# A change to a kernel

A Trainium2 kernel in Tile. Each change is traced through the code before it is run; then its result is given, and at the end why.

## The inputs

From the reference program:

~~~python
D_MODEL = 2048
BATCH = 1
SEQ = 512
DEPTH = 1
BRANCH_WIDTH = 1024
N_BRANCH = 3
A_HEADS = 8
A_KV_HEADS = 2
A_HEAD_DIM = 128
A_WIDTH = A_HEADS * A_HEAD_DIM
IDX_HEADS = 16
IDX_DIM = 64
TOPK_MAX = 256
IDX_SCALE = (IDX_DIM ** -0.5) * (IDX_HEADS ** -0.5)
A_SCALE = A_HEAD_DIM ** -0.5
B_HEADS = 8
B_Q_RANK = 512
B_KV_RANK = 256
B_NOPE = 128
B_ROPE = 64
B_QK_DIM = B_NOPE + B_ROPE
B_V = 128
B_WIDTH = B_HEADS * B_V
B_SCALE = B_QK_DIM ** -0.5
ROPE_THETA = 10000.0
N_MEM = 256
C_HEADS = 4
C_HEAD_DIM = 256
C_WIDTH = C_HEADS * C_HEAD_DIM
C_SCALE = C_HEAD_DIM ** -0.5
REL_BUCKETS = 32
REL_MAX_DIST = 128
Q_BLOCK = 128
EPS = 1e-6
IN_SIZES = (
    A_WIDTH,
    A_KV_HEADS * A_HEAD_DIM,
    A_KV_HEADS * A_HEAD_DIM,
    A_WIDTH,
    IDX_HEADS * IDX_DIM,
    IDX_DIM,
    IDX_HEADS,
    B_Q_RANK,
    B_KV_RANK,
    B_ROPE,
    B_WIDTH,
    C_WIDTH,
    C_WIDTH,
    N_BRANCH * D_MODEL,
)
IN_WIDTH = int(sum(IN_SIZES))
_drawn_inputs = setup_inputs
def setup_inputs(seed: int = 0) -> dict:
    key = jax.random.key(seed)
    ks = jax.random.split(key, 24)
    f32 = jnp.float32
    def nrm(k, shape, fan_in):
        return jax.random.normal(k, shape, f32) * (fan_in ** -0.5)
    def gain(k, shape):
        return 1.0 + 0.02 * jax.random.normal(k, shape, f32)
    x = jax.random.normal(ks[0], (BATCH, SEQ, D_MODEL), f32)
    mem = jax.random.normal(ks[1], (BATCH, N_MEM, D_MODEL), f32)
    positions = jnp.broadcast_to(jnp.arange(SEQ, dtype=jnp.int32)[None, :], (BATCH, SEQ))
    rel_bias = 0.5 * jax.random.normal(ks[2], (REL_BUCKETS, A_HEADS), f32)
    return {
        "x": x,
        "mem": mem,
        "positions": positions,
        "rel_bias": rel_bias,
        "norm_g": gain(ks[3], (DEPTH, D_MODEL)),
        "mem_norm_g": gain(ks[4], (DEPTH, D_MODEL)),
        "w_in": nrm(ks[5], (DEPTH, D_MODEL, IN_WIDTH), D_MODEL),
        "a_q_norm_g": gain(ks[6], (DEPTH, A_HEAD_DIM)),
        "a_k_norm_g": gain(ks[7], (DEPTH, A_HEAD_DIM)),
        "b_q_lat_norm_g": gain(ks[8], (DEPTH, B_Q_RANK)),
        "b_kv_lat_norm_g": gain(ks[9], (DEPTH, B_KV_RANK)),
        "w_b_uq": nrm(ks[10], (DEPTH, B_Q_RANK, B_HEADS * B_QK_DIM), B_Q_RANK),
        "w_b_ukv": nrm(ks[11], (DEPTH, B_KV_RANK, B_HEADS * (B_NOPE + B_V)), B_KV_RANK),
        "b_q_norm_g": gain(ks[12], (DEPTH, B_QK_DIM)),
        "b_k_norm_g": gain(ks[13], (DEPTH, B_QK_DIM)),
        "w_mem_kv": nrm(ks[14], (DEPTH, D_MODEL, 2 * C_WIDTH), D_MODEL),
        "c_q_norm_g": gain(ks[15], (DEPTH, C_HEAD_DIM)),
        "c_k_norm_g": gain(ks[16], (DEPTH, C_HEAD_DIM)),
        "w_branch": nrm(ks[17], (DEPTH, N_BRANCH, BRANCH_WIDTH, D_MODEL), BRANCH_WIDTH),
        "w_out": nrm(ks[18], (DEPTH, D_MODEL, D_MODEL), D_MODEL),
    }
def setup_inputs(seed=0):
    import zlib
    import numpy as np
    out = dict(_drawn_inputs(seed))
    spreads = {}
    factors = {'norm_g': 8.0,
     'mem_norm_g': 8.0,
     'a_q_norm_g': 8.0,
     'a_k_norm_g': 8.0,
     'b_q_lat_norm_g': 8.0,
     'b_kv_lat_norm_g': 8.0,
     'b_q_norm_g': 8.0,
     'b_k_norm_g': 8.0,
     'c_q_norm_g': 8.0,
     'c_k_norm_g': 8.0}
    for name, (base, spread) in spreads.items():
        noise = np.random.default_rng([zlib.crc32(name.encode()), seed]).standard_normal(out[name].shape)
        drawn = base * np.exp(spread * noise) if base else spread * noise
        out[name] = __import__('jax').numpy.asarray(drawn.astype(out[name].dtype))
    for name, factor in factors.items():
        out[name] = (out[name] * factor).astype(out[name].dtype)
    return out
~~~

## The kernel

This version passes the check below. Parts that the changes do not touch are left out, as marked.

~~~python
import math
from contextlib import ExitStack, contextmanager
import numpy as np
import concourse.bass as bass
import concourse.tile as tile
from concourse import mybir
from concourse._compat import with_exitstack
F32 = mybir.dt.float32
F32R = mybir.dt.float32r
BF = mybir.dt.bfloat16
I32 = mybir.dt.int32
AF = mybir.ActivationFunctionType
OP = mybir.AluOpType
AX = mybir.AxisListType
PSUM = bass.MemoryType.PSUM
DRAM = bass.MemoryType.DRAM
P = 128
T = 512
NT = T // P
D = 2048
KT = D // P
NM = 256
EPS = 1e-6
NEG = -1e30
LOW = -3.0e38
TOPK = 128
AQ, AK, AV, AZ, IQ, IK, IW = 0, 1024, 1280, 1536, 2560, 3584, 3648
BCQ, BCKV, BKPE, BZ = 3664, 4176, 4432, 4496
CQ, CZ, GA = 5520, 6544, 7568
IN_W = 13712
IDX_SCALE = (64 ** -0.5) * (16 ** -0.5)
A_SCALE = 128 ** -0.5
B_SCALE = 192 ** -0.5
C_SCALE = 256 ** -0.5
BUCKET_START = [LOW] + list(range(1, 17)) + [
    math.ceil(16 * 8.0 ** ((b - 16) / 16)) for b in range(17, 32)]
def constants():
    c = np.zeros((P, 33), np.float32)
    c[:, 0] = np.tile(np.asarray(BUCKET_START, np.float32), 4)
    c[:, 1:33] = (10000.0 ** (-np.arange(0, 64, 2) / 64)).astype(np.float32)[None]
    return c
PE = object()
EST = {}
STALL = []
class Engine:
    def __init__(self, plan, eng, kind):
        self._plan, self._eng, self._kind = plan, eng, kind
    def __getattr__(self, name):
        f = getattr(self._eng, name)
        if name == "dma_start":
            q = "q_" + self._kind
            return lambda *a, **k: self._plan.call(f, q, name, a, k)
        if self._kind == "pool":
            return f
        return lambda *a, **k: self._plan.call(f, self._kind, name, a, k)
class Plan:
    def __init__(self):
        self.clock = dict(pe=0.0, act=0.0, dve=0.0, dma=0.0)
        self.wrote, self.read = {}, {}
    @staticmethod
    def _aps(a, k):
        return [x for x in list(a) + list(k.values()) if isinstance(x, bass.AP)]
# ... lines 63 to 126 left out
    def done(name, book, but=None):
        return max((t for k, t in book.get(name, {}).items() if k != but), default=0.0)
    def ready(self, waits, slack, slack_pe):
        t = max([x.next_free() if isinstance(x, Ring) else self.done(x.tensor.name, self.wrote)
                 for x in waits if x is not PE], default=0.0)
        return t + (slack_pe if any(x is PE or isinstance(x, Ring) for x in waits) else slack)
class Slots:
    def __init__(self, plan, pool):
        self.plan, self.pool, self.past = plan, pool, {}
    def free(self, tag, n):
        past = self.past.get(tag, ())
        if len(past) < n:
            return 0.0
        return max(self.plan.done(past[-n], self.plan.read), self.plan.done(past[-n], self.plan.wrote))
    def tile(self, shape, dt, name, tag=None, bufs=1):
        tag = tag or name
        t = self.pool.tile(shape, dt, name=name, tag=tag, bufs=bufs)
        self.plan.read[t.tensor.name] = {"slot": self.free(tag, bufs)}
        self.past.setdefault(tag, []).append(t.tensor.name)
        return t
class Ring(Slots):
    def __init__(self, plan, pool, name, n, hold=False):
        super().__init__(plan, pool)
        self.name, self.n, self.hold, self.held = name, n, hold, set()
    def next_free(self):
        past = self.past.get(self.name, ())
        if len(past) >= self.n and past[-self.n] in self.held:
            return math.inf
        return self.free(self.name, self.n)
    def bank(self, shape):
        t = self.tile(shape, F32, self.name, self.name, self.n)
        if self.hold:
            self.held.add(t.tensor.name)
        return t
    def release(self, t):
        self.held.discard(t.tensor.name)
class Core:
    def __init__(self, nc, plan):
        self._nc = nc
        self.tensor = Engine(plan, nc.tensor, "pe")
        self.vector = Engine(plan, nc.vector, "dve")
        self.scalar = Engine(plan, nc.scalar, "act")
        self.gpsimd = Engine(plan, nc.gpsimd, "pool")
        self.sync = Engine(plan, nc.sync, "sync")
    def __getattr__(self, name):
        return getattr(self._nc, name)
def bc(ap, shape, axis):
    return ap.unsqueeze(axis).to_broadcast(shape)
FL = {}
class Flags(set):
    def __init__(self, plan):
        self.plan = plan
    def add(self, x):
        set.add(self, x)
        FL.setdefault(x, round(self.plan.clock["pe"] / 1e3, 1))
class Kern:
    LOOK = 4
    LOOK2 = 4
    Q0 = 1
    NRAW = 3
    def __init__(self, ctx, tc, A, out, dbg=None):
        self.plan = Plan()
        self.ctx, self.tc, self.nc, self.A, self.out = ctx, tc, Core(tc.nc, self.plan), A, out
        self.dbg = dbg or {}
    @contextmanager
    def slots(self, name, **k):
        with self.tc.tile_pool(name=name, bufs=1, **k) as p:
            yield Slots(self.plan, p)
    def rsqrt(self, pool, y, v, n):
        nc = self.nc
        t = pool.tile([P, n], F32, name="rs_t", tag="rs_t%d" % n, bufs=2)
        ii = pool.tile([P, n], I32, name="rs_i", tag="rs_i%d" % n, bufs=2)
        nc.vector.tensor_scalar(ii, v.bitcast(I32), 1, None, op0=OP.logical_shift_right)
        nc.vector.tensor_scalar(y.bitcast(I32), ii, -1.0, float(0x5F3759DF), op0=OP.mult, op1=OP.add)
        for _ in range(3):
            nc.vector.tensor_tensor(t, y, y, op=OP.mult)
            nc.vector.scalar_tensor_tensor(t, t, -0.5, v, op0=OP.mult, op1=OP.mult)
            nc.vector.scalar_tensor_tensor(y, t, 1.5, y, op0=OP.add, op1=OP.mult)
    def split(self, hi, lo, src, gain=None):
        nc = self.nc
        if gain is None:
            nc.scalar.activation(hi, src, AF.Copy)
            nc.vector.tensor_tensor(lo, src, hi, op=OP.subtract)
        else:
            nc.scalar.activation(hi, src, AF.Copy, scale=gain)
            nc.vector.scalar_tensor_tensor(lo, src, gain, hi, op0=OP.mult, op1=OP.subtract)
    def chunk(self, w, nk, cols, act, mode, nb, evac, need=None):
        self.chunks.append(dict(w=w, nk=nk, cols=cols, act=act, mode=mode, nb=nb, evac=evac, need=need))
    def stream(self):
        nc = self.nc
        mm = nc.tensor.matmul
        units, loads, lidx = [], [], {}
        for ci, c in enumerate(self.chunks):
            for k in range(c["nk"]):
                if k % 2 == 0:
                    loads.append((ci, k))
                lidx[ci, k] = len(loads) - 1
                units.append((ci, k))
        raw, hl = {}, {}
        nload = nsplit = 0
        def load_upto(n):
            nonlocal nload
            while nload < min(n, len(loads)):
                ci, k = loads[nload]
                c = self.chunks[ci]
                r = self.wp.tile([P, 2, 512], F32, name="wraw", tag="wraw", bufs=self.NRAW)
                nc.sync.dma_start(r[:, :, :c["cols"]],
                                  c["w"][k * P:(k + 2) * P, :].rearrange("(k p) c -> p k c", p=P))
                raw[nload] = r
                nload += 1
        def split_upto(n):
            nonlocal nsplit
            while nsplit < min(n, len(units)):
                ci, k = units[nsplit]
                j = lidx[ci, k]
                load_upto(j + self.NRAW)
                w = self.chunks[ci]["cols"]
                h = self.wp.tile([P, 512], F32R, name="whi", tag="whi", bufs=6)
                l = self.wp.tile([P, 512], F32R, name="wlo", tag="wlo", bufs=6)
                self.split(h[:, :w], l[:, :w], raw[j][:, k % 2, :w])
                hl[ci, k] = (h, l)
                nsplit += 1
# ... lines 249 to 252 left out
        for i, (ci, k) in enumerate(units):
            c = self.chunks[ci]
            split_upto(i + 1 + min(self.LOOK if c["nb"] == 4 else self.LOOK2, i))
            need = c["need"](k) if callable(c["need"]) else c["need"]
            while need and need not in self.flags:
                yield "stall"
            if k == 0:
                if c.get("pre"):
                    c["pre"]()
                c["ps"] = [self.pg.bank([P, 512]) for _ in range(c["nb"])]
            wh, wl = hl.pop((ci, k))
            ah, al = c["act"](k)
            s, e = k == 0, k == c["nk"] - 1
            for b in range(c["nb"]):
                p = c["ps"][b]
                if c["mode"] == "tm":
                    n = c["cols"]
                    sl = slice(b * P, (b + 1) * P)
                    mm(p[:, :n], ah[:, sl], wh[:, :n], start=s, stop=False)
                    mm(p[:, :n], ah[:, sl], wl[:, :n], start=False, stop=False)
                    mm(p[:, :n], al[:, sl], wh[:, :n], start=False, stop=e)
                else:
                    m = min(P, c["cols"] - b * P)
                    sl = slice(b * P, b * P + m)
                    mm(p[:m], wh[:, sl], ah, start=s, stop=False)
                    mm(p[:m], wh[:, sl], al, start=False, stop=False)
                    mm(p[:m], wl[:, sl], ah, start=False, stop=e)
                if not (e and b == c["nb"] - 1):
                    yield
            if e:
                c["evac"](c["ps"])
                yield
    SLACK = 0.0
    SLACK_PE = 1000.0
    GAP = 3
    BOOT = 4
    BACKLOG = 3000.0
    def defer(self, fs):
        for f in fs:
            self.later += [f] + [lambda: None] * (self.GAP - 1)
    def run(self, main, threads):
        live = [dict(gen=g, wait=()) for g in threads]
        def when(th):
            w = th["wait"]
            if isinstance(w, str):
                return 0.0 if w in self.flags else None
            return self.plan.ready(w or (), self.SLACK, self.SLACK_PE)
        def step(th):
            try:
                th["wait"] = next(th["gen"])
            except StopIteration:
                live.remove(th)
        def sweep():
            for th in list(live):
                for _ in range(4):
                    c = self.plan.clock
                    t = when(th)
                    if t is None or t > c["pe"] or max(c["dve"], c["act"]) > c["pe"] + self.BACKLOG:
                        break
                    step(th)
                    if th not in live or th["wait"] is None:
                        break
        def force():
            c = [(when(th), i) for i, th in enumerate(live) if when(th) not in (None, math.inf)]
            if self.later:
                self.later.pop(0)()
                return
            assert c, "deadlock"
            t, i = min(c)
            self.plan.clock["pe"] = max(self.plan.clock["pe"], t)
            step(live[i])
# ... lines 324 to 335 left out
    def setup(self):
        nc, A = self.nc, self.A
        cp = self.cp
        self.g_m = cp.tile([P, KT], F32, name="g_m")
        jp = cp.tile([P, P], I32, name="jp")
        nc.gpsimd.iota(jp, pattern=[[1, P]], base=0, channel_multiplier=-1)
        self.ident = cp.tile([P, P], F32, name="ident")
        warm = cp.tile([P, 1], F32, name="warm")
        nc.vector.memset(warm, 0.0)
        nc.scalar.activation(warm, warm, AF.Copy)
        nc.vector.tensor_scalar(self.ident, jp, 0.0, None, op0=OP.is_equal)
        self.identb = cp.tile([P, P], BF, name="identb")
        nc.vector.tensor_scalar(self.identb, jp, 0.0, None, op0=OP.is_equal)
        self.mneg = cp.tile([P, P], F32, name="mneg")
        nc.vector.tensor_scalar(self.mneg, jp, 0.0, NEG, op0=OP.is_gt, op1=OP.mult)
        self.mlow = cp.tile([P, P], F32, name="mlow")
        nc.vector.tensor_scalar(self.mlow, jp, 0.0, LOW, op0=OP.is_gt, op1=OP.mult)
        self.mnegb = cp.tile([P, P], BF, name="mnegb")
        nc.vector.tensor_copy(self.mnegb, self.mneg)
    def small_loads(self):
        nc, A, cp = self.nc, self.A, self.cp
        self.cst = cp.tile([P, 33], F32, name="cst")
        nc.gpsimd.dma_start(self.cst, A["consts"])
        def col(name, src, n):
            t = cp.tile([P, n], F32, name=name)
            nc.gpsimd.dma_start(t, src.rearrange("o (n p) -> p (o n)", p=P),)
            return t
# ... lines 363 to 371 left out
        self.g_bqr = cp.tile([P, 64], F32, name="g_bqr")
        nc.gpsimd.dma_start(self.g_bqr, A["b_q_norm_g"][:, P:].to_broadcast([P, 64]))
        self.g_bkr = cp.tile([P, 64], F32, name="g_bkr")
        nc.gpsimd.dma_start(self.g_bkr, A["b_k_norm_g"][:, P:].to_broadcast([P, 64]))
    def rotary_tables(self, pool):
        nc, A, cp = self.nc, self.A, self.cp
        pos = A["positions"]
        pi = pool.tile([P, NT], I32, name="pos_i")
        nc.gpsimd.dma_start(pi, pos.rearrange("o (n p) -> p (o n)", p=P))
        pf = pool.tile([P, NT], F32, name="pos_f")
        nc.vector.tensor_copy(pf, pi)
        n = NT * 32
        ang = pool.tile([P, NT, 32], F32, name="ang")
        nc.vector.tensor_tensor(ang, bc(pf, [P, NT, 32], 2), bc(self.cst[:, 1:33], [P, NT, 32], 1),
                                op=OP.mult)
        k = pool.tile([P, NT, 32], F32, name="rk")
        kh = pool.tile([P, NT, 32], F32, name="rkh")
        kl = pool.tile([P, NT, 32], F32, name="rkl")
        M = 12582912.0
# ... lines 391 to 393 left out
        nc.vector.tensor_tensor(kl, k, kh, op=OP.subtract)
        two_pi = 2 * math.pi
        c1 = float(np.float32(round(two_pi * 2 ** 9) / 2 ** 9))
# ... lines 397 to 404 left out
        self.sin = cp.tile([P, NT, 32], F32, name="sin")
        self.cos = cp.tile([P, NT, 32], F32, name="cos")
# ... lines 407 to 411 left out
    def sum_squares(self, pool, xs, dst):
        nc = self.nc
        junk = pool.tile([P, 1024], BF, name="junk", tag="junk")
        parts = pool.tile([P, 4], F32, name="parts", tag="parts", bufs=2)
        for i, x in enumerate(xs):
            nc.scalar.activation(junk[:, :x.shape[1]], x, AF.Square, accum_out=parts[:, i:i + 1])
        nc.vector.tensor_reduce(dst, parts[:, :len(xs)], axis=AX.X, op=OP.add)
# ... lines 419 to 422 left out
        def finish():
            k0, pt = prev
            ks = range(k0, k0 + per)
            ps = [pt[:, k - k0].rearrange("p a b -> p (a b)") for k in ks]
            for k, x in zip(ks, ps):
                nc.scalar.activation(hi[:, k], x, AF.Copy, scale=gain[:, k:k + 1])
            for k, x in zip(ks, ps):
                nc.vector.scalar_tensor_tensor(lo[:, k], x, gain[:, k:k + 1], hi[:, k], op0=OP.mult,
                                               op1=OP.subtract)
                self.flags.add("%s%d" % (name, k))
# ... lines 433 to 445 left out
    def mem_thread(self, pool, hi, lo):
# ... lines 447 to 451 left out
        ss = pool.tile([P, 2], F32, name="m_ss")
        v = pool.tile([P, 2], F32, name="m_v")
# ... lines 454 to 458 left out
    def x_thread(self, pool, hi, lo):
# ... lines 460 to 464 left out
        ss = pool.tile([P, NT], F32, name="x_ss")
        rs = pool.tile([P, NT], F32, name="x_rs")
        v = pool.tile([P, NT], F32, name="x_v")
        for t in range(NT):
            xs.append([])
            for q in range(2):
                x = pool.tile([P, 1024], F32, name="px", tag="px", bufs=8)
# ... lines 472 to 487 left out
    def spill_tile(self, key, nb, cols):
        t = self.dp.tile([P, nb, cols], F32, name="sp_" + key)
        self.sp[key] = t
        return t
    def to_dram(self, key, nb, cols, parts=P, scale=None):
        nc = self.nc
        dt = self.spill_tile(key, nb, cols)
        def evac(ps):
            for b in range(nb):
                st = self.wp.tile([P, 512], F32, name="stage", tag="stage", bufs=5)
                src, dst = ps[b][:parts, :cols], st[:parts, :cols]
                sc = 1.0 if scale is None else scale()[:, b:b + 1]
                if b % 2 == 0:
                    nc.scalar.activation(dst, src, AF.Copy, scale=sc)
                elif scale is None:
                    nc.vector.tensor_copy(dst, src)
                else:
                    nc.vector.tensor_scalar(dst, src, sc, None, op0=OP.mult)
                nc.gpsimd.dma_start(dt[:parts, b], dst)
            self.flags.add(key)
        return evac
    def tanh_to_dram(self, key):
        nc = self.nc
        dt = self.spill_tile(key, 4, 512)
        def evac(ps):
            for b in range(4):
                st = self.wp.tile([P, 512], F32, name="stage", tag="stage", bufs=5)
                nc.scalar.activation(st, ps[b], AF.Tanh, scale=0.5)
                nc.gpsimd.dma_start(dt[:, b], st)
            self.flags.add(key)
        return evac
    def latent_thread(self):
        nc = self.nc
        yield "bcq"
        for key, n, gain, (hi, lo) in (("bcq", 512, self.g_bl, self.cqT), ("bckv", 256, self.g_bk, self.ckT)):
            yield key
            raw = self.lp.tile([P, NT, 512], F32, name="lraw", tag="lraw", bufs=1)
            nc.gpsimd.dma_start(raw[:, :, :n], self.sp[key][:, :, :n])
            ss = self.lp.tile([P, NT], F32, name="l_ss", tag="l_ss")
            rs = self.lp.tile([P, NT], F32, name="l_rs", tag="l_rs")
            v = self.lp.tile([P, NT], F32, name="l_v", tag="l_v")
            yield [raw]
            junk = self.lp.tile([P, 512], BF, name="junk", tag="junk")
# ... lines 531 to 544 left out
    def kpe_thread(self):
# ... lines 546 to 548 left out
        raw = pool.tile([P, NT, 64], F32, name="kpe_raw")
        nc.gpsimd.dma_start(raw, self.sp["bckv"][:, :, 256:320])
        self.kpe_ss = pool.tile([P, NT], F32, name="kpe_ss")
        self.kpe = pool.tile([P, NT, 2, 64], F32, name="kpe")
        yield [raw]
        junk = pool.tile([P, 64], BF, name="junk64")
# ... lines 555 to 560 left out
    def rotate(self, pool, dst, src, g):
        nc = self.nc
        x = pool.tile([P, NT, 64], F32, name="ro_x", tag="ro_x")
        a = pool.tile([P, NT, 32], F32, name="ro_a", tag="ro_a")
        b = pool.tile([P, NT, 32], F32, name="ro_b", tag="ro_b")
# ... lines 566 to 573 left out
    def softmax(self, pool, pr, ps, scale, tag):
        nc = self.nc
        st = pool.tile([P, 4], F32, name=tag + "st", tag=tag + "st", bufs=2)
        nc.vector.tensor_reduce(st[:, 0:1], ps, axis=AX.X, op=OP.max, negate=True)
        nc.vector.tensor_tensor(st[:, 1:2], st[:, 0:1], scale, op=OP.mult)
        yield [st]
        nc.scalar.activation(pr, ps, AF.Exp, bias=st[:, 1:2], scale=scale, accum_out=st[:, 2:3])
        yield [st]
        nc.vector.reciprocal(st[:, 3:4], st[:, 2:3])
        nc.vector.tensor_scalar(pr, pr, st[:, 3:4], None, op0=OP.mult)
    def c_thread(self):
        nc = self.nc
        yield "bpool"
        with self.slots("cpool") as pool:
            def load(h):
                c, j = divmod(h, 2)
                sl = slice(j * 256, (j + 1) * 256)
                q = pool.tile([P, NT, 256], F32, name="c_q", tag="c_q")
                k = pool.tile([P, 2, 256], F32, name="c_k", tag="c_k")
                v = pool.tile([P, 2, 256], F32, name="c_v", tag="c_v")
                nc.gpsimd.dma_start(q, self.sp["cq%d" % c][:, :, sl])
                nc.gpsimd.dma_start(k, self.sp["ck%d" % c][:, :, sl])
                nc.gpsimd.dma_start(v, self.sp["cv%d" % c][:, :, sl])
                return q, k, v
            q, k, v = load(0)
            for h in range(4):
                c, j = divmod(h, 2)
                yield [q, k, v]
                ss = pool.tile([P, 6], F32, name="c_ss", tag="c_ss")
                rs = pool.tile([P, 6], F32, name="c_rs", tag="c_rs")
                vv = pool.tile([P, 6], F32, name="c_vv", tag="c_vv")
                junk = pool.tile([P, 256], BF, name="c_junk", tag="c_junk")
# ... lines 606 to 609 left out
                vh = pool.tile([P, 2, 256], F32R, name="c_vh", tag="c_vh")
                vl = pool.tile([P, 2, 256], F32R, name="c_vl", tag="c_vl")
                self.split(vh, vl, v)
                qh = pool.tile([P, 2, 512], F32R, name="c_qh", tag="c_qh")
                ql = pool.tile([P, 2, 512], F32R, name="c_ql", tag="c_ql")
                kh = pool.tile([P, 2, 256], F32R, name="c_kh", tag="c_kh")
                kl = pool.tile([P, 2, 256], F32R, name="c_kl", tag="c_kl")
# ... lines 617 to 639 left out
                for t2 in range(2):
                    pr = pool.tile([P, 2, 256], F32, name="c_pr", tag="c_pr")
                    ph = pool.tile([P, 2, 2, P], F32R, name="c_ph", tag="c_ph")
                    pl = pool.tile([P, 2, 2, P], F32R, name="c_pl", tag="c_pl")
# ... lines 644 to 677 left out
                    o = pool.tile([P, 2, 256], F32, name="c_o", tag="c_o", bufs=1)
# ... lines 679 to 682 left out
    def b_thread(self):
# ... lines 684 to 687 left out
        with self.slots("bpool") as pool:
            self.flags.add("bpool")
            def load(h):
                c, j = divmod(h, 2)
                q = pool.tile([P, NT, 192], F32, name="b_q", tag="b_q")
                kv = pool.tile([P, NT, 256], F32, name="b_kv", tag="b_kv")
                nc.gpsimd.dma_start(q, self.sp["uq%d" % c][:, :, j * 192:(j + 1) * 192])
                nc.gpsimd.dma_start(kv, self.sp["ukv%d" % c][:, :, j * 256:(j + 1) * 256])
                return q, kv
            q, kv = load(0)
            for h in range(8):
                yield [q, kv]
                ss = pool.tile([P, 8], F32, name="b_ss", tag="b_ss")
                rs = pool.tile([P, 8], F32, name="b_rs", tag="b_rs")
                vv = pool.tile([P, 8], F32, name="b_vv", tag="b_vv")
                junk = pool.tile([P, 192], BF, name="b_junk", tag="b_junk")
# ... lines 704 to 708 left out
                vh = pool.tile([P, NT, P], F32R, name="b_vh", tag="b_vh")
                vl = pool.tile([P, NT, P], F32R, name="b_vl", tag="b_vl")
                self.split(vh, vl, kv[:, :, P:])
                qr = pool.tile([P, NT, 64], F32, name="b_qr", tag="b_qr")
                self.rotate(pool, qr, q[:, :, P:], self.g_bqr)
                qh = pool.tile([P, 512], F32R, name="b_qh", tag="b_qh")
                ql = pool.tile([P, 512], F32R, name="b_ql", tag="b_ql")
                kh = pool.tile([P, 512], F32R, name="b_kh", tag="b_kh")
                kl = pool.tile([P, 512], F32R, name="b_kl", tag="b_kl")
                qs = pool.tile([P, 512], F32R, name="b_qs", tag="b_qs")
                rh = pool.tile([P, 512], F32R, name="b_rh", tag="b_rh")
                rl = pool.tile([P, 512], F32R, name="b_rl", tag="b_rl")
                def turn(src, n):
                    pt = self.pb.bank([P, 512])
                    for t in range(NT):
                        nc.tensor.transpose(pt[:n, t * P:(t + 1) * P], src(t), self.ident)
                    return pt
# ... lines 726 to 734 left out
                kr = pool.tile([P, NT, P], F32, name="b_kr", tag="b_kr")
# ... lines 736 to 753 left out
                for tp in (0, 1):
                    ph = pool.tile([P, NT, 2, P], F32R, name="b_ph", tag="b_ph")
                    pl = pool.tile([P, NT, 2, P], F32R, name="b_pl", tag="b_pl")
                    for i in range(2):
                        t = 2 * tp + i
                        S = (t + 1) * P
# ... lines 760 to 766 left out
                        pr = pool.tile([P, 512], F32, name="b_pr", tag="b_pr", bufs=2)
                        yield from self.softmax(pool, pr[:, :S], pg[:, :S], rs[:, t:t + 1], "b_")
                        yield [pr, self.pb]
                        pt = self.pb.bank([P, NT, P])
                        for b in range(t + 1):
                            nc.tensor.transpose(pt[:, b], pr[:, b * P:(b + 1) * P], self.ident)
                        yield [pt]
                        self.split(ph[:, :t + 1, i], pl[:, :t + 1, i], pt[:, :t + 1])
                    yield [ph, pl, vh, vl, self.pb]
                    po = self.pb.bank([P, 2, P])
                    nblk = 2 * tp + 2
                    for b in range(nblk):
                        i0 = 0 if b < nblk - 1 else 1
                        for n, (x, y) in enumerate(((vh, ph), (vh, pl), (vl, ph))):
                            nc.tensor.matmul(po[:, i0:], x[:, b], y[:, b, i0:],
# ... lines 782 to 784 left out
                    o = pool.tile([P, 256], F32, name="b_o", tag="b_o", bufs=2)
                    nc.scalar.activation(o, po.rearrange("p a b -> p (a b)"), AF.Copy)
                    nc.gpsimd.dma_start(
                        self.sp["oB%d" % (h // 4)][:, h % 4, tp * 256:(tp + 1) * 256], o)
            yield "idx"
        self.flags.add("B")
    def idx_thread(self):
# ... lines 792 to 794 left out
        with self.slots("ipool") as pool:
            ikw = pool.tile([P, 512], F32, name="ikw")
            nc.gpsimd.memset(ikw, 0.0)
            nc.gpsimd.dma_start(ikw[:80], self.sp["ikw"][:80, 0])
            def load(hp):
                c, j = divmod(hp, 4)
                q = pool.tile([P, 512], F32, name="i_q", tag="i_q", bufs=2)
                nc.gpsimd.dma_start(q, self.sp["iq%d" % c][:, j])
                return q
            q = load(0)
            kh = pool.tile([P, 512], F32R, name="i_kh")
            kl = pool.tile([P, 512], F32R, name="i_kl")
            yield [ikw]
            for o in (0, 64):
                nc.scalar.activation(kh[o:o + 64], ikw[:64], AF.Copy)
                nc.vector.tensor_tensor(kl[o:o + 64], ikw[:64], kh[:64], op=OP.subtract)
            yield [self.pa]
            pt = self.pa.bank([P, NT, P])
            for t in range(NT):
                nc.tensor.transpose(pt[:, t], ikw[:, t * P:(t + 1) * P], self.ident)
            yield [pt]
            iw = pool.tile([P, NT, 16], F32, name="iw")
            nc.scalar.activation(iw, pt[:, :, 64:80], AF.Copy, scale=IDX_SCALE)
            sc = [None] + [pool.tile([P, (t + 1) * P], F32, name="sc%d" % t) for t in range(1, NT)]
            pend = None
            def finish(pd, t, h):
                S = (t + 1) * P
                r = pool.tile([P, 512], F32, name="i_r", tag="i_r", bufs=2)
                nc.scalar.activation(r[:, :S], pd[:, :S], AF.Relu)
                if h == 0:
                    nc.vector.tensor_scalar(sc[t], r[:, :S], iw[:, t, 0:1], None, op0=OP.mult)
                else:
                    nc.vector.scalar_tensor_tensor(sc[t], r[:, :S], iw[:, t, h:h + 1], sc[t],
                                                   op0=OP.mult, op1=OP.add)
            for hp in range(8):
                yield [q]
                s0 = pool.tile([P, 512], F32R, name="i_s0", tag="i_s0", bufs=2)
                s1 = pool.tile([P, 512], F32R, name="i_s1", tag="i_s1", bufs=2)
                nc.scalar.activation(s0[:64], q[:64], AF.Copy)
                nc.vector.tensor_tensor(s0[64:], q[:64], s0[:64], op=OP.subtract)
                nc.scalar.activation(s1[64:], q[64:], AF.Copy)
                nc.vector.tensor_tensor(s1[:64], q[64:], s1[64:], op=OP.subtract)
                if hp < 7:
                    q = load(hp + 1)
                for t in range(1, NT):
                    for a, st in ((0, s0), (1, s1)):
                        S = (t + 1) * P
                        yield [s0, s1, kh, kl, self.pa]
                        pd = self.pa.bank([P, 512])
                        nc.tensor.matmul(pd[:, :S], st[:, t * P:S], kh[:, :S], start=True, stop=False)
                        nc.tensor.matmul(pd[:, :S], st[:, t * P:S], kl[:, :S], start=False, stop=True)
                        if pend:
                            yield [pend[0]]
# ... lines 848 to 852 left out
            ones = pool.tile([P, 512], F32, name="i_one")
            nc.vector.memset(ones, 1.0)
            mx = pool.tile([P, 8], F32, name="i_mx")
            for t in range(1, NT):
                S = (t + 1) * P
                nc.vector.tensor_tensor(sc[t][:, t * P:], sc[t][:, t * P:], self.mlow, op=OP.add)
                wk = pool.tile([P, 512], F32, name="i_wk", tag="i_wk")
# ... lines 860 to 866 left out
                eq = pool.tile([P, 512], F32, name="i_eq", tag="i_eq")
                cm = pool.tile([P, 512], F32, name="i_cm", tag="i_cm")
                cnt = pool.tile([P, 2], F32, name="i_cnt", tag="i_cnt", bufs=2)
# ... lines 870 to 883 left out
    def a_prepare(self):
        nc, A, pool = self.nc, self.A, self.ap
        pq = self.a_pq = pool.tile([P, T], F32, name="pq")
        pk = self.a_pk = pool.tile([P, NT, 32], F32, name="pk")
        pi = pool.tile([P, T], I32, name="pi", tag="a_st", bufs=2)
        pos = A["positions"]
        nc.gpsimd.dma_start(pi, bass.AP(tensor=pos.tensor, offset=pos.offset, ap=[[0, P], [1, T]]))
        ki = pool.tile([P, NT, 32], I32, name="ki")
        rb = pool.tile([P, 2, 8], F32, name="rb")
# ... lines 893 to 899 left out
        akv = pool.tile([P, NT, 512], F32, name="akv", tag="bm", bufs=4)
# ... lines 901 to 905 left out
        df = pool.tile([P, 8], F32, name="df")
        nc.vector.tensor_tensor(df, rb[:, 0], rb[:, 1], op=OP.subtract)
        tab = self.a_tab = pool.tile([P, 3, 8, 4], BF, name="tab")
        nc.gpsimd.memset(tab, 0.0)
        pc = pool.tile([P, 3, 8], BF, name="pc")
# ... lines 911 to 917 left out
        ss = pool.tile([P, NT, 2], F32, name="a_ss")
        rs = pool.tile([P, NT, 2], F32, name="a_rs")
        junk = self.a_junk = pool.tile([P, P], BF, name="a_junk")
# ... lines 921 to 924 left out
        vh = pool.tile([P, NT, 256], F32R, name="a_vh")
        vl = pool.tile([P, NT, 256], F32R, name="a_vl")
        self.split(vh, vl, akv[:, :, 256:])
        yield [ss]
        vv = pool.tile([P, NT * 2], F32, name="a_vv")
# ... lines 930 to 935 left out
        kh = pool.tile([P, 2, T], F32R, name="a_kh")
        kl = pool.tile([P, 2, T], F32R, name="a_kl")
# ... lines 938 to 945 left out
    def a_bias(self, t, bm):
        nc, pool = self.nc, self.ap
        S = (t + 1) * P
        for b in range(t + 1):
            for jh in range(2):
                yield [self.rb]
                pb = self.rb.bank([P, 16, 8, 4])
                for jq in range(2):
                    j0 = jh * 16 + jq * 8
                    st = pool.tile([P, 8, P], BF, name="a_st", tag="a_st", bufs=2)
# ... lines 956 to 970 left out
    def a_heads(self, t, g):
        nc, pool = self.nc, self.ap
        (kh, kl), (vh, vl) = self.a_k, self.a_v
        ring = self.ra
        S = (t + 1) * P
        vs = slice(g * P, (g + 1) * P)
        def til(shape, dt, name, bufs=1):
            return pool.tile(shape, dt, name="a%d_%s" % (g, name), tag="a%d_%s" % (g, name), bufs=bufs)
        def load(j):
            q = til([P, 2, P], F32, "q", 2)
            nc.gpsimd.dma_start(q, self.sp["aq%d" % g][:, t, j * 256:(j + 1) * 256])
            return q
# ... lines 983 to 1055 left out
    def a_bias_thread(self):
# ... lines 1057 to 1059 left out
        with self.slots("apool") as self.ap:
# ... lines 1061 to 1063 left out
            for t in range(NT):
# ... lines 1065 to 1067 left out
                self.bm[t] = [self.ap.tile([P, 4, 512], F32, name="bm", tag="bm", bufs=4) for _ in range(2)]
# ... lines 1069 to 1073 left out
    def a_thread(self, g):
        yield "a ready"
        for t in range(NT):
            yield from self.a_heads(t, g)
            self.flags.add("A%d %d" % (g, t))
    def z_chunk(self, n, c, col):
# ... lines 1080 to 1082 left out
        def pre():
            o = self.tp.tile([P, 4, 512], F32, name="z_o", tag="ld", bufs=2)
            nc.gpsimd.dma_start(o, self.sp["o%s%d" % (key, c)])
            box["o"] = o
        def evac(ps):
            ths = []
            for b in range(4):
                th = self.tp.tile([P, 512], F32, name="z_t", tag="tmp", bufs=4)
                nc.scalar.activation(th, ps[b], AF.Tanh, scale=0.5)
                nc.vector.scalar_tensor_tensor(th, th, 1.0, ps[b], op0=OP.add, op1=OP.mult)
                ths.append(th)
            def rest(b, th):
                nc.vector.scalar_tensor_tensor(th, th, 0.5, box["o"][:, b], op0=OP.mult, op1=OP.mult)
                self.split(self.uh[:, 4 * c + b], self.ul[:, 4 * c + b], th)
                self.flags.add("u%d%d" % (n, 4 * c + b))
            self.defer([lambda b=b, th=th: rest(b, th) for b, th in enumerate(ths)])
        self.chunk(self.A["w_in"][0, :, col:col + 512], KT, 512, self.act_h, "fm", 4, evac, key)
        self.chunks[-1]["pre"] = pre
    def branch_chunk(self, i, n, c):
        nc = self.nc
        box = {}
        def pre():
            g = self.tp.tile([P, 4, 512], F32, name="y_g", tag="ld", bufs=2)
            nc.gpsimd.dma_start(g, self.sp["g%d%d" % (n, c)])
            box["g"] = g
        def evac(ps):
            ts = []
            for b in range(4):
                t = self.m[:, 4 * c + b]
                if i:
                    t = self.tp.tile([P, 512], F32, name="y_t", tag="tmp", bufs=4)
                nc.vector.scalar_tensor_tensor(t, box["g"][:, b], 1.0, ps[b], op0=OP.add, op1=OP.mult)
                ts.append(t)
            def rest(b, t):
                d = 4 * c + b
                m = self.m[:, d]
                if i == 1:
                    nc.vector.tensor_tensor(m, m, t, op=OP.add)
                else:
                    nc.vector.tensor_tensor(t, m, t, op=OP.add)
                    self.split(self.mh[:, d], self.ml[:, d], t)
                    self.flags.add("m%d" % d)
# ... lines 1125 to 1130 left out
    def out_chunk(self, c):
# ... lines 1132 to 1136 left out
        def pre():
            g = self.tp.tile([P, 4, 512], F32, name="x_r", tag="ld", bufs=2)
            nc.gpsimd.dma_start(g, x[:, :, cs])
            box["x"] = g
        def evac(ps):
            for b in range(4):
                t = self.tp.tile([P, 512], F32, name="o_t", tag="tmp", bufs=4)
                nc.vector.scalar_tensor_tensor(t, ps[b], 0.5, box["x"][:, b], op0=OP.mult, op1=OP.add)
                nc.sync.dma_start(o[:, b, cs], t)
# ... lines 1146 to 1148 left out
    def build(self):
        ctx, tc, A = self.ctx, self.tc, self.A
        self.flags, self.sp, self.chunks, self.later = Flags(self.plan), {}, [], []
        pool = lambda n, **k: ctx.enter_context(self.slots(n, **k))
        self.cp = pool("cp")
        self.wp = pool("wp")
# ... lines 1155 to 1158 left out
        self.pg = Ring(self.plan, ctx.enter_context(tc.tile_pool(name="pg", bufs=4, space=PSUM)), "pg", 4)
        banks = ctx.enter_context(ExitStack())
        ring = lambda n, k, hold=False: Ring(self.plan, banks.enter_context(
            tc.tile_pool(name=n, bufs=k, space=PSUM)), n, k, hold)
        self.pa, self.pb = ring("pa", 2), ring("pb", 2)
        def swap_rings():
            banks.close()
            self.ra, self.rb = ring("ra", 3, True), ring("rb", 1)
# ... lines 1167 to 1169 left out
        self.mem_rs = self.cp.tile([P, 2], F32, name="mem_rs")
        hh = self.hp.tile([P, KT, T], F32R, name="hh", tag="hh")
        hl = self.hp.tile([P, KT, T], F32R, name="hl", tag="hl")
        self.act_h = lambda k: (hh[:, k], hl[:, k])
        self.mask = [self.pers.tile([P, (t + 1) * P], F32, name="mask%d" % t) for t in range(NT)]
        win = A["w_in"][0]
        spool = ExitStack()
        sp = spool.enter_context(self.slots("spool"))
        lpool = ExitStack()
        tpool = ExitStack()
        memh = sp.tile([P, KT, NM], F32R, name="memh")
        meml = sp.tile([P, KT, NM], F32R, name="meml")
        def swap_to_latents():
            spool.close()
            self.lp = lpool.enter_context(self.slots("lpool"))
            self.cqT = [self.lp.tile([P, 4, T], F32R, name="cqT%d" % i) for i in range(2)]
            self.ckT = [self.lp.tile([P, 2, T], F32R, name="ckT%d" % i) for i in range(2)]
        def swap_to_tail():
            ppool.close()
            self.tp = tpool.enter_context(self.slots("tpool"))
            self.uh = self.tp.tile([P, 8, T], F32R, name="uh")
            self.ul = self.tp.tile([P, 8, T], F32R, name="ul")
            self.m = self.tp.tile([P, KT, T], F32, name="m")
        def swap_h():
            self.mh = self.hp.tile([P, KT, T], F32R, name="mh", tag="hh")
            self.ml = self.hp.tile([P, KT, T], F32R, name="ml", tag="hl")
        def pre(f):
            self.chunks[-1]["pre"] = f
        wm = A["w_mem_kv"][0]
        for c in range(4):
            key = ("ck0", "ck1", "cv0", "cv1")[c]
            self.chunk(wm[:, c * 512:(c + 1) * 512], KT, 512, lambda k: (memh[:, k], meml[:, k]), "tm", 2,
                       self.to_dram(key, 2, 512, scale=lambda: self.mem_rs), lambda k: "mem%d" % k)
        self.chunk(win[:, BCQ:BCQ + 512], KT, 512, self.act_h, "tm", 4, self.to_dram("bcq", 4, 512), "x")
        pre(swap_to_latents)
        self.chunk(win[:, BCKV:BCKV + 320], KT, 320, self.act_h, "tm", 4, self.to_dram("bckv", 4, 320))
        for c in range(2):
            self.chunk(win[:, CQ + c * 512:CQ + (c + 1) * 512], KT, 512, self.act_h, "tm", 4,
                       self.to_dram("cq%d" % c, 4, 512))
        wu = A["w_b_uq"][0]
        for c in range(4):
            self.chunk(wu[:, c * 384:(c + 1) * 384], 4, 384,
                       lambda k: (self.cqT[0][:, k], self.cqT[1][:, k]), "tm", 4,
                       self.to_dram("uq%d" % c, 4, 384), "bcqT")
        wk = A["w_b_ukv"][0]
        for c in range(4):
            self.chunk(wk[:, c * 512:(c + 1) * 512], 2, 512,
                       lambda k: (self.ckT[0][:, k], self.ckT[1][:, k]), "tm", 4,
                       self.to_dram("ukv%d" % c, 4, 512), "bckvT")
        self.chunk(win[:, AK:AK + 512], KT, 512, self.act_h, "tm", 4, self.to_dram("akv", 4, 512), "kpe")
        pre(lambda: (lpool.close(), self.flags.add("latents done")))
        self.chunk(win[:, IK:IK + 80], KT, 80, self.act_h, "fm", 1, self.to_dram("ikw", 1, 512, 80))
        for c in range(2):
            self.chunk(win[:, IQ + c * 512:IQ + (c + 1) * 512], KT, 512, self.act_h, "fm", 4,
                       self.to_dram("iq%d" % c, 4, 512))
        for c in range(2):
            self.chunk(win[:, AQ + c * 512:AQ + (c + 1) * 512], KT, 512, self.act_h, "tm", 4,
                       self.to_dram("aq%d" % c, 4, 512))
        for key in "ABC":
            for c in range(2):
                self.spill_tile("o%s%d" % (key, c), 4, 512)
        for n in (2, 1, 0):
            for c in range(4):
                col = GA + n * D + c * 512
                self.chunk(win[:, col:col + 512], KT, 512, self.act_h, "fm", 4,
                           self.tanh_to_dram("g%d%d" % (n, c)))
        zcol = (AZ, BZ, CZ)
        for i, n in enumerate((2, 1, 0)):
            for c in range(2):
                self.z_chunk(n, c, zcol[n] + c * 512)
                if i == 0 and c == 0:
                    self.chunks[-1]["need"] = "A"
                    f0 = self.chunks[-1]["pre"]
                    self.chunks[-1]["pre"] = lambda f0=f0: (swap_to_tail(), f0())
            for c in range(4):
                self.branch_chunk(i, n, c)
                if i == 2 and c == 0:
                    f1 = self.chunks[-1]["pre"]
                    self.chunks[-1]["pre"] = lambda f1=f1: (swap_h(), f1())
        for c in range(4):
            self.out_chunk(c)
        self.g_m = self.cp.tile([P, KT], F32, name="g_m")
        self.mem_in = [sp.tile([P, 2, 512], F32, name="px", tag="px", bufs=8) for _ in range(4)]
# ... lines 1253 to 1262 left out
def hybrid_block_kernel(ctx: ExitStack, tc: tile.TileContext, A, out):
    Kern(ctx, tc, A, out).build()
_INS = ["x", "mem", "positions", "rel_bias", "norm_g", "mem_norm_g", "w_in", "a_q_norm_g", "a_k_norm_g",
        "b_q_lat_norm_g", "b_kv_lat_norm_g", "w_b_uq", "w_b_ukv", "b_q_norm_g", "b_k_norm_g", "w_mem_kv",
        "c_q_norm_g", "c_k_norm_g", "w_branch", "w_out"]
def kernel(**inputs):
# ... lines 1269 to 1273 left out
    A = {name: nc.dram_tensor(name, a.shape, mybir.dt.from_np(a.dtype), kind="ExternalInput").ap()
         for name, a in arrays.items()}
    out = nc.dram_tensor("out", (1, T, D), F32, kind="ExternalOutput").ap()
# ... lines 1277 to 1281 left out
~~~

## The check

Each version is built for the chip and then run in the instruction-level simulator with its race detector on. The run must end, and the outputs must be finite and agree with the reference within bounds. A version can fail by a data race, a semaphore race, a deadlock, NaN or inf, wrong values, a read of memory that it has not written, or a refusal by the build. The simulator fills memory that was never written with NaN and refuses most reads of bytes that still belong to an earlier tile. Tile gives a tile its slot at its first write; tiles of one tag take their slots in the order in which the code first writes them, while other ready work may be reordered; a deadlock over slots is found when the kernel is built. The race detector takes semaphore waits and drains, with what follows from them, as order. Queue order serves between TensorE's matmuls and transposes, except in the row-tile case below; on another engine it does not order a compute instruction's write after an earlier compute instruction's read, whatever the distance. It also counts as data races, when nothing orders them, two engines on one PSUM bank and 32-partition quadrant, reads included; two matmuls from different row tiles of one tiling mode into one bank and quadrant; and two Pool instructions in which different Q7 cores both read or both write the same 16 partitions, the cores being counted from each operand's start partition. A wait on an engine's compute instruction covers its earlier compute instructions. Most reads of SBUF or PSUM bytes last written under another tensor's name are refused, padding included.

## Change 1, to the kernel above

~~~diff
--- before.py
+++ after.py
@@ -211,7 +211,7 @@
             nc.scalar.activation(hi, src, AF.Copy, scale=gain)
             nc.vector.scalar_tensor_tensor(lo, src, gain, hi, op0=OP.mult, op1=OP.subtract)
     def chunk(self, w, nk, cols, act, mode, nb, evac, need=None):
-        self.chunks.append(dict(w=w, nk=nk, cols=cols, act=act, mode=mode, nb=nb, evac=evac, need=need))
+        self.chunks.append(dict(w=w if isinstance(w, list) else [w], nk=nk, cols=cols, act=act, mode=mode, nb=nb, evac=evac, need=need))
     def stream(self):
         nc = self.nc
         mm = nc.tensor.matmul
@@ -230,8 +230,12 @@
                 ci, k = loads[nload]
                 c = self.chunks[ci]
                 r = self.wp.tile([P, 2, 512], F32, name="wraw", tag="wraw", bufs=self.NRAW)
-                nc.sync.dma_start(r[:, :, :c["cols"]],
-                                  c["w"][k * P:(k + 2) * P, :].rearrange("(k p) c -> p k c", p=P))
+                c0 = 0
+                for w in c["w"]:
+                    n = w.shape[1]
+                    nc.sync.dma_start(r[:, :, c0:c0 + n],
+                                      w[k * P:(k + 2) * P, :].rearrange("(k p) c -> p k c", p=P))
+                    c0 += n
                 raw[nload] = r
                 nload += 1
         def split_upto(n):
@@ -282,8 +286,8 @@
             if e:
                 c["evac"](c["ps"])
                 yield
-    SLACK = 0.0
-    SLACK_PE = 1000.0
+    SLACK = 500.0
+    SLACK_PE = 1500.0
     GAP = 3
     BOOT = 4
     BACKLOG = 3000.0
@@ -793,9 +797,8 @@
         yield "C"
         yield "iq1"
         with self.slots("ipool") as pool:
-            ikw = pool.tile([P, 512], F32, name="ikw")
-            nc.gpsimd.memset(ikw, 0.0)
-            nc.gpsimd.dma_start(ikw[:80], self.sp["ikw"][:80, 0])
+            ikw = pool.tile([P, NT, 80], F32, name="ikw")
+            nc.gpsimd.dma_start(ikw, self.sp["bckv"][:, :, 320:400])
             def load(hp):
                 c, j = divmod(hp, 4)
                 q = pool.tile([P, 512], F32, name="i_q", tag="i_q", bufs=2)
@@ -804,17 +807,17 @@
             q = load(0)
             kh = pool.tile([P, 512], F32R, name="i_kh")
             kl = pool.tile([P, 512], F32R, name="i_kl")
-            yield [ikw]
+            yield [ikw, self.pa]
+            pt = self.pa.bank([P, 512])
+            for t in range(NT):
+                nc.tensor.transpose(pt[:64, t * P:(t + 1) * P], ikw[:, t, :64], self.ident)
+            yield [pt]
             for o in (0, 64):
-                nc.scalar.activation(kh[o:o + 64], ikw[:64], AF.Copy)
-                nc.vector.tensor_tensor(kl[o:o + 64], ikw[:64], kh[:64], op=OP.subtract)
-            yield [self.pa]
-            pt = self.pa.bank([P, NT, P])
-            for t in range(NT):
-                nc.tensor.transpose(pt[:, t], ikw[:, t * P:(t + 1) * P], self.ident)
-            yield [pt]
+                nc.scalar.activation(kh[o:o + 64], pt[:64], AF.Copy)
+            for o in (0, 64):
+                nc.vector.tensor_tensor(kl[o:o + 64], pt[:64], kh[:64], op=OP.subtract)
             iw = pool.tile([P, NT, 16], F32, name="iw")
-            nc.scalar.activation(iw, pt[:, :, 64:80], AF.Copy, scale=IDX_SCALE)
+            nc.scalar.activation(iw, ikw[:, :, 64:], AF.Copy, scale=IDX_SCALE)
             sc = [None] + [pool.tile([P, (t + 1) * P], F32, name="sc%d" % t) for t in range(1, NT)]
             pend = None
             def finish(pd, t, h):
@@ -1202,7 +1205,8 @@
                        self.to_dram(key, 2, 512, scale=lambda: self.mem_rs), lambda k: "mem%d" % k)
         self.chunk(win[:, BCQ:BCQ + 512], KT, 512, self.act_h, "tm", 4, self.to_dram("bcq", 4, 512), "x")
         pre(swap_to_latents)
-        self.chunk(win[:, BCKV:BCKV + 320], KT, 320, self.act_h, "tm", 4, self.to_dram("bckv", 4, 320))
+        self.chunk([win[:, BCKV:BCKV + 320], win[:, IK:IK + 80]], KT, 400, self.act_h, "tm", 4,
+                   self.to_dram("bckv", 4, 400))
         for c in range(2):
             self.chunk(win[:, CQ + c * 512:CQ + (c + 1) * 512], KT, 512, self.act_h, "tm", 4,
                        self.to_dram("cq%d" % c, 4, 512))
@@ -1218,7 +1222,6 @@
                        self.to_dram("ukv%d" % c, 4, 512), "bckvT")
         self.chunk(win[:, AK:AK + 512], KT, 512, self.act_h, "tm", 4, self.to_dram("akv", 4, 512), "kpe")
         pre(lambda: (lpool.close(), self.flags.add("latents done")))
-        self.chunk(win[:, IK:IK + 80], KT, 80, self.act_h, "fm", 1, self.to_dram("ikw", 1, 512, 80))
         for c in range(2):
             self.chunk(win[:, IQ + c * 512:IQ + (c + 1) * 512], KT, 512, self.act_h, "fm", 4,
                        self.to_dram("iq%d" % c, 4, 512))
~~~

### Trace

1. The diff, hunk by hunk.
 - `chunk`: `w` becomes a one-element list unless it is already a list.
 - `load_upto`: one DMA per list member into columns `c0:c0+n` of a `wraw` tile (3 slots). It assigns `n`.
 - `SLACK` goes from 0 to 500 and `SLACK_PE` from 1000 to 1500; both are trace-time numbers.
 - `idx_thread`: `ikw` is now `[P, NT, 80]`, loaded from `sp["bckv"][:, :, 320:400]`. The memset is gone.
 - `idx_thread`: one `pa` bank takes four transposes into `pt[:64]`. `kh` and `kl` come from `pt`, and `iw` comes from `ikw`.
 - `build`: the bckv chunk takes two column ranges and 400 columns, with spill `[P,4,400]`. The 80-column IK chunk and spill "ikw" are removed.

2. Weight list. `w=w if isinstance(w, list) else [w]` wraps every AP. The printed widths are 512, 384 and 320+80. For k=0 of bckv, c0=0 and n=320 fill `r[:, :, 0:320]`; then c0=320 and n=80 fill `r[:, :, 320:400]`. The split reads `raw[j][:, k % 2, :400]`, so every byte read was written. The last trip, k=14, reads rows 1792 to 2047, inside D=2048. The branch_chunk and out_chunk calls to `chunk` are left out, as are lines 249 to 252 of stream.

3. Does `n = w.shape[1]` disturb anything? The function is `load_upto(n)` and its loop test is `while nload < min(n, len(loads))`, so the parameter is overwritten. The first call from `split_upto` is `load_upto(0 + 3)`. After load 0, n is 512, and the loop no longer stops at 3.
 The printed chunks give these loads: mem 32, bcq 8, bckv 8, cq 16, uq 8, ukv 4, akv 8, iq 16, aq 16, gates 96, z 48. That is 260, plus branch and out, whose `nk` is hidden. With their weight heights of 1024 and 2048 they would add 48 and 32, for 340.
 At bckv n ends at 80 while `nload` is 41 to 48, below 80, so the loop goes on. The next chunk restores 512, and uq gives 384, above 340. All loads are therefore traced in the first call.

4. Does tracing 340 loads through three slots lock the build? Load 3 needs the slot of load 0, whose release needs the splits of units 0 and 1. Those run on ScalarE and VectorE and need only load 0 and free `whi`/`wlo` slots. Unit 0's matmuls free its `whi`, and they need `memh` from mem_thread, not load 3. Generally, load j+3 waits for the consumers of load j, and these consumers need loads up to j and earlier results. First writes of tag `wraw` stay in the order 0, 1, 2 and so on, which is also the order of consumption. No data cycle appears.

5. Could the sync queue close a cycle? The bcq units (loads 32 to 39) need `hh` from x_thread. If its x loads go on sync and were traced after the weight loads, a queue held strictly to trace order would put them behind load 43, which waits for bcq's splits. Those wait for `whi` slots, hence for bcq matmuls, hence for x: a cycle. The engine issuing the x loads is in a left-out part. However, order by tag binds only the first writes of `wraw`; other ready work may be placed ahead of a load that lacks a slot. The x loads use tag `px` and can be placed while load 43 has no slot. The output stores on sync come last and hold back no weight load. The question closes under that slot rule, though it remains the largest risk.

6. Can a split read a recycled `raw[j]`? The dictionary keeps the tile object for load j. The later tile in its slot gets the slot only after a release that depends on all accessors of tile j, including splits traced later. The read therefore sees load j's bytes.

7. Timing numbers. The early loads and the new slacks change what `Plan` predicts and so how threads interleave in the trace. The printed `need` values are flags such as "x", "bcqT", "kpe", "A", not times. When the main stream stalls, `force` picks the least finite `when`, so 500 extra does not block it. `Ring.next_free` can return `math.inf` for held banks; the bodies of a_heads and the rest of run are left out, so whether another interleaving could leave only infinite waits cannot be seen. No printed line shows one.

8. The bckv chunk in mode "tm": each matmul writes `p[:, :400]`, 1600 bytes in a 2048-byte bank. Start is set at k=0, stop on the third matmul at k=15. `to_dram("bckv", 4, 400)` copies `ps[b][:128, :400]` to a 512-wide stage tile and stores it to `dt[:, b]`, a whole 400-wide row. The latent thread still reads `[:, :, :256]` and the kpe thread 256:320, unchanged positions. Columns 320:400 are IK to IK+80, 64 key dimensions followed by 16 head weights.

9. Removed block. The hunk header puts `yield "C"` at line 793 and `yield "iq1"` at 794, so idx_thread holds no wait for flag "ikw". The printed `need` values never name it. The bckv flag is set well before "iq1". Hidden waits in other threads cannot be checked.

10. New `ikw`. The DMA covers all of `[P, 4, 80]`, so dropping the memset leaves no unwritten byte. Size falls from 2048 to 1280 bytes per partition. Source and destination are both F32, so there is no cast.

11. Transposes. For t=0, the input `ikw[:, 0, :64]` is 128 tokens by 64 and the output is `pt[:64, 0:128]`; t=3 writes 384:512. The four outputs tile the 64 rows fully. The Trainium skill's page "PSUM — Partial Sum Buffer" says several transposes may share a bank with the first flag, since nothing accumulates. Reads stop at partition 63, so unwritten rows 64 to 127 are untouched.

12. `kh[o:o + 64]` from `pt[:64]` at o=0 and 64 is legal for ScalarE in PSUM. `kl[o:o + 64]` reads one PSUM input and SBUF `kh[:64]`, both from partition 0; a VectorE instruction may take one PSUM tensor. Are ScalarE and VectorE together on this bank? Two accesses by different engines to one bank inside one tensor get an ordering semaphore from Tile, so the second ScalarE read and the first VectorE read do not overlap. Values match the old ones: both halves of `kh` hold the same rows, as the stacked high and low queries need.

13. `iw` from `ikw[:, :, 64:]` is `[P, 4, 16]`, token-major. The old path reached the same layout by transposing rows 64:80. The scale is unchanged. `pa` still gives one bank here before the score loop.

14. Weighing. The layout and arithmetic of the merged chunk close, as do bank use and initialisation. The riskiest new access is the run of `wraw` writes traced far ahead through the overwritten `n`; it closes by the release that depends on each tile's splits and by the freedom to place other ready work first. A build-time slot deadlock is the main alternative, followed by a hold-ring deadlock in hidden code. The forecast is a pass, with weaker prefetch planning.

Verdict before the run: it passes the check (chance of passing: 62 in 100).

### Result

The version deadlocked.

~~~text
DeadlockException: Deadlock detected!
Tile wraw_159 (needed by I-160, InstDMACopy from kernel.py::122) is waiting for a slot of tag 'wraw' (without tag= or offset=, a tile's tag is its name) of pool 'wp' (bufs=3); all of that tag's slots are held by wraw_153, wraw_155, wraw_157.
If the tiles on a line above must be live at the same time, raise bufs= for their tag or give some of them another tag.
  line 1280, in kernel: with tile.TileContext(nc) as tc:
~~~

## Trying a fix

The message has wraw_159, first written by I-160, waiting for one of the 3 slots of `wraw`, held by wraw_153, wraw_155 and wraw_157. Names two apart leave room for one tile and one DMA per load, so likely these are loads 0 to 3, traced with no split between them. A call such as `load_upto(j + self.NRAW)` with j=0 asks for 3. The added line `n = w.shape[1]` then overwrites that bound with 512, and `nload < min(n, len(loads))` lets load 3 through. Its slot needs the splits of load 0, which are traced only after the call returns. Step 4's claim that the scheduler can still reach them is refuted. The repair must leave the bound intact; renaming the width does so, while a larger `NRAW` would only move the deadlock.

~~~diff
--- before.py
+++ after.py
@@ -233,8 +233,8 @@
                 c0 = 0
                 for w in c["w"]:
-                    n = w.shape[1]
-                    nc.sync.dma_start(r[:, :, c0:c0 + n],
+                    wn = w.shape[1]
+                    nc.sync.dma_start(r[:, :, c0:c0 + wn],
                                       w[k * P:(k + 2) * P, :].rearrange("(k p) c -> p k c", p=P))
-                    c0 += n
+                    c0 += wn
                 raw[nload] = r
                 nload += 1
~~~

With the bound kept, load j+3 is traced only after load j's two splits, as in the passing kernel. The merged chunk still fills 320+80=400 columns with two DMAs, and the split waits for both. No tile grows and `ikw` shrinks, so space is no new risk. What remains is a fault the deadlock hid: the new slacks may reorder threads in left-out code, or the index path may fail. The printed lines show neither, so a pass is likelier. Chance of passing: 86 in 100.

The patched version passed the check.

The patched version passed in the simulator and was not run on a chip. The run confirms that the rename cures the fault: the bound holds again, no order is added, and the two-range load stays. "No tile grows" is false against the kernel before the change: `self.to_dram("bckv", 4, 400)` widens that DRAM spill from 320 to 400 columns. The new slacks and the index path passed together, not singly.

## Why change 1 failed

Two of the deciding rules are the check's and Tile's: a tile takes its slot at its first write, and an earlier tile's release depends on all its accessors; they lock the build only where something also keeps those accessors from being placed first. Before the change nothing in `load_upto` assigned `n`. The call `load_upto(j + self.NRAW)` therefore never requested a tile whose slot still depended on a split not yet traced.

On a chip. The build stops while the instructions are being ordered, so no program exists and nothing reaches a chip.

The trace in hindsight. Step 3 found the overwritten bound and its effect. Step 4 lost it with "No data cycle appears": it assumed that splits traced hundreds of loads later could be ordered ahead of a load with no slot. The build shows that they did not free the slots here. What kept the scheduler from placing them first is not printed. The printed code held the warning: `load_upto(j + self.NRAW)` stands before the split of each unit, which keeps requests at most two loads ahead of the load being split, three loads in all.

Step 5 leaned on the same freedom and looked for trouble at load 43, far beyond the fourth. It also said that load 43 waits for bcq's splits; with three slots it waits directly for the splits of load 40, which belongs to bckv. Bcq's splits are reached only indirectly, for example through load 40's own wait for the slot of load 37 and through the `whi` and `wlo` slots.

Step 14 named a slot deadlock as the main alternative but called the effect "weaker prefetch planning". Its "it closes by the release" rests on steps 4 and 5 and falls with them. The count of 340 loads stands, given the assumed `nk` of the branch and output chunks. The patched version's pass shows that neither the slacks nor the index path hid a second fault that this check finds.

To carry over. When a change adds a local name inside a prefetch helper, check that it does not rebind the parameter that bounds the loop. If it does, compare how many tiles of the tag are written before the last reader of the oldest one is traced with the tag's `bufs`.
